# A change to a kernel

A Trainium2 kernel in raw Bass. Each change is traced through the code before it is run; then its result is given, and at the end why.

## The inputs

From the reference program:

~~~python
D_MODEL = 1024
BATCH = 1
SEQ = 512
DEPTH = 2
CHUNK = 64
Q_BLOCK = 128
EPS = 1e-6
ML_HEADS = 4
ML_HD = 256
ML_W = ML_HEADS * ML_HD
ML_CONV = 4
GLA_HEADS = 4
GLA_DK = 64
GLA_DV = 128
GLA_WK = GLA_HEADS * GLA_DK
GLA_W = GLA_HEADS * GLA_DV
GLA_RANK = 16
GLA_TAU = 16.0
DSA_HEADS = 4
DSA_HD = 128
DSA_W = DSA_HEADS * DSA_HD
IDX_HEADS = 8
IDX_DIM = 64
TOPK_MAX = 256
REL_BUCKETS = 32
REL_MAX_DIST = 128
D_MIX = ML_W + GLA_W + DSA_W
COLUMN_LAYOUT = (
    ('ml_q', ML_W), ('ml_k', ML_W), ('ml_v', ML_W), ('ml_o', ML_W), ('ml_z', ML_W),
    ('ml_i', ML_HEADS), ('ml_f', ML_HEADS),
    ('gla_q', GLA_WK), ('gla_k', GLA_WK), ('gla_v', GLA_W), ('gla_a', GLA_RANK), ('gla_r', GLA_W),
    ('dsa_q', DSA_W), ('dsa_k', DSA_W), ('dsa_v', DSA_W), ('dsa_z', DSA_W),
    ('idx_q', IDX_HEADS * IDX_DIM), ('idx_k', IDX_DIM), ('idx_w', IDX_HEADS),
)
N_IN = sum(width for _, width in COLUMN_LAYOUT)
DEPTH_2 = 1
RWKV_HEAD_DIM = 64
DECAY_LORA = 64
N_DIR = 2
def setup_inputs(seed=0):
    out = dict(first_inputs(seed))
    for name, value in second_inputs(seed + 1).items():
        if name != "x":
            out[name + "_2"] = value
    return out
def setup_inputs(seed=0):
    import zlib
    import numpy as np
    out = dict(_drawn_inputs(seed))
    spreads = {}
    factors = {'ml_conv_b': 6.492,
     'ml_b_i': 64.0,
     'ml_norm_g': 3.843,
     'gla_b_a': 8.0,
     'gla_norm_g': 6.122,
     'dsa_q_g': 8.0,
     'dsa_k_g': 8.0,
     'rel_bias': 5.349,
     'rwkv_w2_2': 22.35,
     'rwkv_a2_2': 8.0,
     'rwkv_k_k_2': 16.924,
     'rwkv_k_a_2': 3.056,
     'rwkv_ln_w_2': 15.224,
     'rwkv_ln_b_2': 64.0,
     'da_lq2_2': 3.403,
     'da_lk2_2': 6.97,
     'da_subln_w_2': 12.445,
     'norm_ple_2': 200.0,
     'da_lq1_2': 3.726,
     'da_lk1_2': 3.182,
     'norm_ffn_2': 3.507,
     'rwkv_r_k_2': 3.645}
    for name, (base, spread) in spreads.items():
        noise = np.random.default_rng([zlib.crc32(name.encode()), seed]).standard_normal(out[name].shape)
        drawn = base * np.exp(spread * noise) if base else spread * noise
        out[name] = jnp.asarray(drawn.astype(out[name].dtype))
    for name, factor in factors.items():
        out[name] = (out[name] * factor).astype(out[name].dtype)
    return out
~~~

## The kernel

This version passes the check below. Parts that the changes do not touch are left out, as marked.

~~~python
from contextlib import ExitStack, contextmanager
import math
import concourse.bass as bass
from concourse import mybir
F32 = mybir.dt.float32
F32R = mybir.dt.float32r
ALU = mybir.AluOpType
ACT = mybir.ActivationFunctionType
AX_X = mybir.AxisListType.X
P = 128
S = 512
T = S // P
# ... lines 13 to 15 left out
CHUNK = 64
PER_HEADS = 4
NCH = S // CHUNK
# ... lines 19 to 59 left out
        self.eng, self.sem, self.n = eng, sem, 0
    def op(self, ins):
        self.n += 1
        ins.then_inc(self.sem, 1)
# ... lines 64 to 102 left out
def product_stage(nc, m, weights, units, splits=(), all_first=False, side=None, banks=NB, norm=None, begun=None, ahead=(), late=(), held=(), stores=(), scaled=None, arrive=(), constants=()):
# ... lines 104 to 112 left out
    bank, before, last_in = [], [], {}
# ... lines 114 to 132 left out
    with stage(nc, *side.names, "loaded", "sq_ready", "pair_ready", "sum_ready", "norm_log", "rstd_ready", "xn_ready", "mm_ready", "granule_used", "act_evac", "dve_evac", "dve_own", "high_ready", "low_ready", "x_high", "late", "stored",
# ... lines 134 to 166 left out
        def _(pe):
# ... lines 168 to 176 left out
            for u, unit in enumerate(units):
                for n in range(unit["granules"]):
# ... lines 179 to 188 left out
                    half = len(order) // 2 if len(ops) > 1 else len(order)
# ... lines 190 to 221 left out
        def _(act):
            def high(g):
                if g >= loaded:
                    act.wait_ge(sem[f"raw{raw_of(g)}_loaded"], loads_of(g))
                act.activation(m.wh[:, split_of(g), :], m.raw[:, raw_of(g), :], ACT.Copy).then_inc(sem["high_ready"], 1)
# ... lines 227 to 233 left out
            for n, (x, h, l) in enumerate(splits[0:4] if scaled else ()):
                act.wait_ge(sem["xn_ready"], n + 1)
                act.activation(h, x, ACT.Copy).then_inc(sem["x_high"], 1)
# ... lines 237 to 241 left out
            if norm:
                act.wait_ge(sem["sum_ready"], 1)
                act.activation(m.tmp[:, 0, :], m.ps[:, banks - 1, :], ACT.Ln, bias=m.eps, scale=1.0 / D).then_inc(sem["norm_log"], 1)
                act.wait_ge(sem["norm_log"], 1)
                act.activation(m.tmp[:, 1, :], m.tmp[:, 0, :], ACT.Exp, scale=-0.5).then_inc(sem["rstd_ready"], 1)
            for n, (x, h, l) in enumerate(splits):
# ... lines 248 to 253 left out
                act.activation(h, x, ACT.Copy).then_inc(sem["x_high"], 1)
# ... lines 255 to 272 left out
        def _(pool):
            for dst, value in constants:
                pool.memset(dst, value).then_inc(sem["constants_set"], 1)
            for g in range(split, to_split):
# ... lines 277 to 279 left out
                pool.tensor_tensor(m.wl[:, split_of(g), :], m.raw[:, raw_of(g), :], m.wh[:, split_of(g), :].bitcast(F32),
                                   ALU.subtract).then_inc(sem["low_ready"], 1)
        @block.vector
        def _(dve):
# ... lines 284 to 297 left out
            if scaled:
                by, rstd, program = scaled
                lead = program(dve, sem)
                for n, (x, h, l) in enumerate(splits):
# ... lines 302 to 305 left out
                    if n:
                        x, h, l = splits[n - 1]
                        dve.wait_ge(sem["x_high"], n)
                        dve.tensor_tensor(l, x, h.bitcast(F32), ALU.subtract).then_inc(sem["x_low"], 1)
# ... lines 310 to 312 left out
                dve.tensor_tensor(l, x, h.bitcast(F32), ALU.subtract).then_inc(sem["x_low"], 1)
                for _ in lead:
                    pass
            for n, (x, h, l) in enumerate(() if scaled else splits):
# ... lines 317 to 319 left out
                dve.tensor_tensor(l, x, h.bitcast(F32), ALU.subtract).then_inc(sem["x_low"], 1)
# ... lines 321 to 435 left out
        own = Chain(dve, sem[own_n])
# ... lines 437 to 446 left out
def split_side(name, items):
    high, low = f"{name}_high", f"{name}_low"
    def scalar(act, sem):
        turn = 0
        for turn_at, ready, x, h, l in items:
# ... lines 452 to 456 left out
            act.activation(h, x, ACT.Copy).then_inc(sem[high], 1)
        yield
    def vector(dve, sem):
        turn = 0
        for n, (turn_at, ready, x, h, l) in enumerate(items):
# ... lines 462 to 465 left out
            dve.tensor_tensor(l, x, h.bitcast(F32), ALU.subtract).then_inc(sem[low], 1)
        yield
    return Side([high, low], lambda pe, sem: iter(()), scalar, vector)
def residual_side(m, name, bank, ends, counts, gain, xn, loads=0):
    sq, taken, total, log, rstd, done, high, low = (f"{name}_{n}" for n in ("sq", "taken", "sum", "log", "rstd", "xn", "high", "low"))
    acc, two = m.rs[:, 1, :], (m.tmp[:, 2, :], m.tmp[:, 3, :])
# ... lines 472 to 495 left out
    def last(act, sem):
# ... lines 497 to 502 left out
        for k in range(KD):
# ... lines 504 to 506 left out
            act.activation(m.x.high(k), xn[:, k, :], ACT.Copy).then_inc(sem[high], 1)
        yield
    def vector(dve, sem):
# ... lines 510 to 532 left out
        for k in range(KD):
# ... lines 534 to 536 left out
            dve.tensor_tensor(m.x.low(k), xn[:, k, :], m.x.high(k).bitcast(F32), ALU.subtract).then_inc(sem[low], 1)
        yield
    return Side([sq, taken, total, log, log + "_pair", rstd, done, high, low], tensor, scalar, vector), (ends[-1] + 1, last)
def scaled_side(m, name, bank, ends, counts, gain, xn, keep=None, loads=0):
    sq, taken, pair, total, log, rstd, done, high, low = (f"{name}_{n}" for n in ("sq", "taken", "pair", "sum", "log", "rstd", "xn", "high", "low"))
    acc, two = m.rs[:, 1, :], (m.tmp[:, 2, :], m.tmp[:, 3, :])
# ... lines 543 to 547 left out
    def scalar(act, sem):
        turn = 0
        for u in range(pairs):
# ... lines 551 to 558 left out
            for k in range(2 * u, 2 * u + 2):
                act.wait_ge(sem[done], k + 1)
                act.activation(m.x.high(k), xn[:, k % 4, :], ACT.Copy).then_inc(sem[high], 1)
# ... lines 562 to 567 left out
    def vector(dve, sem):
        turn = 0
        for u in range(pairs):
# ... lines 571 to 588 left out
            for k in range(2 * u, 2 * u + 2):
                dve.wait_ge(sem[high], k + 1)
                dve.tensor_tensor(m.x.low(k), xn[:, k % 4, :], m.x.high(k).bitcast(F32), ALU.subtract).then_inc(sem[low], 1)
# ... lines 592 to 598 left out
    acc, two = m.rs[:, 1, :], (m.tmp[:, 2, :], m.tmp[:, 3, :])
# ... lines 600 to 629 left out
        own = Chain(dve, sem["embed_own"])
# ... lines 631 to 673 left out
def distance_bias_side(m, banks, vec, loads):
    bucket, rel, flip, halves = m.bias_bucket, m.bias_rel, m.bias_flip, m.rs[0:4, 1:3, 0:320]
    def tensor(pe, sem):
# ... lines 677 to 684 left out
        for h in range(DSA_H):
            if h >= 2:
                pe.wait_ge(sem["flipped"], h - 1)
            pe.matmul(m.ps[:, banks[h % 2], :], flip, m.bias_toep[:, h, :], start=True, stop=True).then_inc(sem["flip_ready"], 1)
            if h == 1:
                yield from turns(2)
    def scalar(act, sem):
# ... lines 692 to 695 left out
        for a in range(2):
            act.activation(halves[:, a, :], m.ps[0:4, banks[a], 0:320], ACT.Copy).then_inc(sem["vec_copied"], 1)
        yield from turns(15)
        for h in range(DSA_H):
            act.wait_ge(sem["flip_ready"], h + 1)
            act.activation(m.bias_toep[:, h, :], m.ps[:, banks[h % 2], :], ACT.Copy).then_inc(sem["flipped"], 1)
# ... lines 702 to 712 left out
def mlstm_gates(m, bank, jobs_before_qk, dve_base=0):
# ... lines 714 to 716 left out
        own = Chain(dve, sem["gates_dve"])
# ... lines 718 to 726 left out
        own.op(dve.scalar_tensor_tensor(out=lf, in0=zf, scalar=0.0, in1=lf, op0=ALU.min, op1=ALU.subtract))
# ... lines 728 to 731 left out
        own.op(dve.scalar_tensor_tensor(out=u, in0=m.gate_i, scalar=m.c1("b_i", 1)[0:ML_H, :], in1=F,
                                        op0=ALU.add, op1=ALU.subtract))
# ... lines 734 to 741 left out
        own = Chain(act, sem["gates_act"])
        yield from turns(4)
        act.wait_ge(sem["z_ready"], 1)
        own.op(act.activation(lf, ab, ACT.Exp, scale=-1.0))
# ... lines 746 to 749 left out
        own.op(act.activation(em, em, ACT.Exp, scale=-1.0))
# ... lines 751 to 770 left out
        own = Chain(dve, sem["last_own"])
        own.op(dve.scalar_tensor_tensor(out=inv, in0=den, scalar=-1.0, in1=em, op0=ALU.mult, op1=ALU.max))
# ... lines 773 to 798 left out
def mlstm_stage(nc, m, ahead):
# ... lines 800 to 802 left out
    with stage(nc, "rows_ready", "qk_ready", "arg_ready", "exp_ready", "w_ready", "num_done", "pv_done", "num_copied",
# ... lines 804 to 812 left out
        def _(pool):
            for g in range(NSPLIT):
                pool.wait_ge(sem["high_ready"], g + 1)
                pool.tensor_tensor(m.wl[:, g, :], m.raw[:, g, :], m.wh[:, g, :].bitcast(F32), ALU.subtract).then_inc(sem["low_ready"], 1)
# ... lines 817 to 847 left out
        def _(act):
            def numerators(h):
                act.wait_ge(sem["num_done"], T * (h + 1))
                act.activation(m.yT[:, 2 * h:2 * h + 2, :], m.ps[:, 3:5, :], ACT.Copy).then_inc(sem["num_copied"], 1)
            for n, (h, j) in enumerate(steps):
                if n == 6:
                    act.wait_ge(sem["raw_loaded"], 16 * len(ahead))
                    for g in range(NSPLIT):
                        act.activation(m.wh[:, g, :], m.raw[:, g, :], ACT.Copy).then_inc(sem["high_ready"], 1)
# ... lines 857 to 863 left out
        def _(dve):
            own = Chain(dve, sem["dve_own"])
            def arguments(n):
# ... lines 867 to 872 left out
                dve.tensor_scalar(a, m.ps[:, (0, 7)[h % 2], j * P:S], m.u_tok[:, j * ML_H + h:j * ML_H + h + 1], 0.0,
                                  ALU.subtract, ALU.max).then_inc(sem["arg_ready"], 1)
# ... lines 875 to 932 left out
def gla_side(m, banks, qkv_jobs, act_jobs):
# ... lines 934 to 936 left out
    A, B = (m.ps[:, b, :] for b in banks[0:2])
    o = [m.ps[:, b, :] for b in banks[2:6]]
    AB = (A, B)
    gn = m.c1("gla_norm", 4)
    def tensor(pe, sem):
# ... lines 942 to 952 left out
        def chunk_pair(r):
            for c in range(2 * r, min(2 * r + 2, NCH - 1)):
# ... lines 955 to 957 left out
        def chunk_sum(c):
# ... lines 959 to 963 left out
            for h in range(GLA_H):
                up, at = 64 * (h % 2), 256 * (c % 2) + (h // 2) * P
                ins = pe.matmul(B[up:up + 64, at:at + P], ktok[lo:lo + 64, h // 2, t * P + up:t * P + up + 64],
                                v[lo:lo + 64, t, h * P:(h + 1) * P], start=True, stop=True)
            ins.then_inc(sem["kv_ready"], 1)
        def read(c):
            pe.wait_ge(sem["state_ready"], c)
            for h in range(GLA_H):
                up = 64 * (h % 2)
                ins = pe.matmul(o[h][:, c * CHUNK:(c + 1) * CHUNK], state[up:up + 64, c % 4, h // 2, :],
                                q[up:up + 64, h // 2, c * CHUNK:(c + 1) * CHUNK], start=False, stop=(c == NCH - 1))
# ... lines 975 to 993 left out
        for r in range(1, NCH // 2):
# ... lines 995 to 998 left out
        read(NCH - 1)
# ... lines 1000 to 1007 left out
    def vector(dve, sem):
        own = Chain(dve, sem["gla_dve"])
# ... lines 1010 to 1016 left out
        for i in range(2):
            dve.wait_ge(sem["gla_log_ready"], i + 1)
            own.op(dve.scalar_tensor_tensor(out=z[:, i, :], in0=z[:, i, :], scalar=0.0, in1=ek[:, i, :],
                                            op0=ALU.min, op1=ALU.subtract))
# ... lines 1021 to 1035 left out
        for r in range(NCH // 2):
            dve.wait_ge(sem["kv_ready"], min(2 * r + 2, NCH - 1))
            for c in range(2 * r, min(2 * r + 2, NCH - 1)):
# ... lines 1039 to 1047 left out
                for a in range(2):
                    ins = dve.tensor_scalar(state[:, new, a, :], src[:, a, :], eq[:, a, c * CHUNK + 63:c * CHUNK + 64], None, ALU.mult)
# ... lines 1050 to 1060 left out
    def scalar(act, sem):
        own = Chain(act, sem["gla_act"])
# ... lines 1063 to 1076 left out
        for i in range(2):
            act.wait_ge(sem["gla_tr_ready"], i + 1)
            act.activation(ktok[:, i, :], AB[i], ACT.Copy).then_inc(sem["copied"], 1)
        yield from turns(6)
        act.wait_ge(sem["read_done"], NCH - 1)
# ... lines 1082 to 1104 left out
        own.op(dve.scalar_tensor_tensor(out=x, in0=x, scalar=(qg if i < DSA_H else kg), in1=rstd, op0=ALU.mult, op1=ALU.mult))
# ... lines 1106 to 1110 left out
def index_side(m, banks, turn_bank, start, base=0, constants_in=0):
    off = m.dsa_off
    steps = [(t, h) for t in range(1, T) for h in range(IDX_H)]
    R = len(banks)
    def tensor(pe, sem):
# ... lines 1116 to 1125 left out
        for n, (t, h) in enumerate(steps):
# ... lines 1127 to 1129 left out
            pe.matmul(m.ps[:, banks[n % R], 0:(t + 1) * P], m.idx_q[lo:lo + 64, h // 2, t * P:(t + 1) * P],
# ... lines 1131 to 1133 left out
    def scalar(act, sem):
        yield from turns(start)
        for n, (t, h) in enumerate(steps):
# ... lines 1137 to 1139 left out
            act.activation(m.tmp[:, n % 4, 0:(t + 1) * P], m.ps[:, banks[n % R], 0:(t + 1) * P], ACT.Relu).then_inc(sem["relu_ready"], 1)
            if n % R == R - 1:
                yield
    def vector(dve, sem):
        own = Chain(dve, sem["idx_own"])
        own.op(dve.memset(off[:, 0, 0:P], 0.0))
        own.wait()
        own.op(dve.memset(off[0:CHUNK, 0, CHUNK:P], OFF))
# ... lines 1148 to 1165 left out
        for t in range(1, T):
            own.op(dve.memset(off[0:CHUNK, t, (t + 1) * P - CHUNK:(t + 1) * P], NEVER))
        own.wait()
    return Side(["weights_turned", "weights_copied", "idx_ready", "relu_ready", "taken", "idx_own"], tensor, scalar, vector)
def topk_side(m):
    off = m.dsa_off
    def vector(dve, sem):
        own = Chain(dve, sem["topk_own"])
        yield
        sc = [off[:, t, 0:(t + 1) * P] for t in range(T)]
        at = [0] * T
        for r8 in range(TOPK // 8):
            for t in range(1, T):
                dve.wait_ge(sem["topk_own"], at[t])
                own.op(dve.max(m.top8[:, t, :], sc[t]))
                at[t] = own.n
            for t in range(1, T):
                dve.wait_ge(sem["topk_own"], at[t])
                own.op(dve.match_replace(sc[t], m.top8[:, t, :], sc[t], GONE))
                at[t] = own.n
# ... lines 1186 to 1192 left out
def dsa_side(m, banks):
    q, k, v, off = m.dsa_q, m.dsa_k, m.dsa_v, m.dsa_off
    sbank, tbank, obank = (m.ps[:, b, :] for b in banks)
# ... lines 1196 to 1230 left out
        own = Chain(dve, sem["dsa_own"])
# ... lines 1232 to 1264 left out
    def scalar(act, sem):
        for g in range(N + 3):
# ... lines 1267 to 1276 left out
            if 0 <= n:
# ... lines 1278 to 1282 left out
                act.activation(m.probT[:, 0:t + 1, t * P:(t + 1) * P], src, ACT.Copy).then_inc(sem["tr_copied"], 1)
# ... lines 1284 to 1300 left out
        own.op(dve.scalar_tensor_tensor(out=o[:, 1:S], in0=ps[:, 0:S - 1], scalar=mp[:, i:i + 1], in1=o[:, 1:S],
                                        op0=ALU.mult, op1=ALU.add))
# ... lines 1303 to 1306 left out
def rwkv_keys_side(m, banks, base=0):
# ... lines 1308 to 1312 left out
    def vector(dve, sem):
        own = Chain(dve, sem["keys_own"])
        yield from turns(3)
        for d, (sg, a, cum, ex, ex_in, ex_neg) in enumerate(temps):
# ... lines 1317 to 1319 left out
            if d == 0:
                dve.tensor_tensor(ex, cum, sg, ALU.subtract).then_inc(sem["first_ex_ready"], 1)
            else:
                total = chunked(cum)[:, :, CHUNK - 1:CHUNK].broadcast_to([P, NCH, CHUNK])
                own.op(dve.tensor_tensor(chunked(ex), total, chunked(cum), ALU.subtract))
# ... lines 1325 to 1331 left out
        for i in range(4):
            dve.wait_ge(sem["keys_sum"], i + 1)
            dve.tensor_scalar(m.tmp[:, i, :], m.ps[:, banks[i], :], 1e-24, None, ALU.max).then_inc(sem["clamped"], 1)
# ... lines 1335 to 1351 left out
        for d, (sg, a, cum, ex, ex_in, ex_neg) in enumerate(temps):
# ... lines 1353 to 1358 left out
            last = CHUNK - 1 if d == 0 else 0
# ... lines 1360 to 1365 left out
    def scalar(act, sem):
# ... lines 1367 to 1371 left out
        for n in range(4):
            act.wait_ge(sem["lora_ready"], n + 1)
            act.activation(temps[n % 2][n // 2], m.ps[:, banks[n], :], ACT.Sigmoid,
# ... lines 1375 to 1393 left out
        for t in range(T):
            act.wait_ge(sem["values_turned"], t + 1)
            act.activation(m.rw_vtok[:, t, :], m.ps[:, banks[t], :], ACT.Copy).then_inc(sem["values_done"], 1)
        yield
    def tensor(pe, sem):
# ... lines 1399 to 1401 left out
        for n in range(4):
            w2, x, rows = (("w2", m.rw_u[:, 12, :]), ("a2", m.rw_u[:, 13, :]))[n // 2] + (HALF[n % 2],)
            pe.matmul(m.ps[:, banks[n], :], m.c2(w2, 512)[rows, 0:P], x[rows, :], start=True, stop=True).then_inc(sem["lora_ready"], 1)
        yield from turns(9)
        pe.wait_ge(sem["first_sig_ready"], 4)
        for i in range(4):
            pe.wait_ge(sem["keys_sq"], i + 1)
            pe.matmul(m.ps[:, banks[i], :], m.halves, square[:, i, :], start=True, stop=True).then_inc(sem["keys_sum"], 1)
        yield from turns(9)
        pe.wait_ge(sem["dve_evac"], base + 12)
        for t in range(T):
            pe.wait_ge(sem["clamped"], t + 1)
            for i in range(4):
                ins = pe.transpose(m.ps[:, banks[t], i * P:(i + 1) * P], v[:, i, t * P:(t + 1) * P], m.ident)
            ins.then_inc(sem["values_turned"], 1)
    return Side(["kk0_ready", "keys_sq", "keys_sum", "keys_log", "inv_ready", "clamped", "keys_done", "values_turned",
                 "values_done", "lora_in", "lora_ready", "first_sig_ready", "first_ex_ready", "first_exp_ready", "keys_own"], tensor, scalar, vector)
HALF = (slice(0, 64), slice(64, 128))
RATE = math.exp(-0.5)
def chunked(x):
    return x.rearrange("p (c n) -> p c n", n=CHUNK)
def every(mask):
# ... lines 1424 to 1429 stand in the diff
        mats = m.rw_mats[:, 8 * d:8 * d + 8, :]
        self.AT, self.BT, self.M, self.MT, self.MbT, self.MkT, self.L, self.T1 = (mats[:, n, :] for n in range(8))
        self.nPZ = mats[:, 0:2, :].rearrange("p a (t n) -> p (a t) n", n=P)
        self.keys = m.rw_keys[d]
        self.kap, self.bet, self.kha = (self.keys[:, n, :] for n in range(3))
        self.rho = [self.keys[:, 3 + n, :] for n in range(2)]
        self.kap_rho = [self.keys[:, 0:4 + n:3 + n, :] for n in range(2)]
        tok = m.rw_tok[d]
# ... lines 1438 to 1440 left out
        self.kap_of, self.bet_of, self.kha_of = ((lambda i, n=n: first[n] if i == 0 else self.keys[:, n, :]) for n in range(3))
        self.rho_of = lambda i: first[3] if i == 0 else self.rho[i % 2]
        self.kap_rho_of = lambda i: m.rw_first_pair[d] if i == 0 else self.kap_rho[i % 2]
# ... lines 1444 to 1449 left out
        self.lev, self.levT = (f, b) if d == 0 else (b, f)
    def at(self, n):
        return n if self.d == 0 else NCH - 1 - n
    def state(self, m, n):
        c = self.at(0)
# ... lines 1455 to 1460 left out
def rwkv_stage(nc, m):
    ways = [Way(m, 0), Way(m, 1)]
    ch = chunked
    PER = 4
    names = ("at_ready", "bt_ready", "a_ready", "at_copied", "mb_masked", "bt_masked", "mk_masked", "bv_ready", "bv_copied",
             "lev_ready", "m_ready", "mt_ready", "t1_ready", "t1_copied", "x_ready", "xt_ready", "pz_ready", "pz_copied",
             "ry_ready", "ry_taken", "gh_ready", "gh_taken", "k_ready", "ex_ready", "exp_ready", "tok_ready")
    with stage(nc, "dve_own", "side_ready", "sig_ready", "gs_ready", "s_ready", "yi_ready", "yi_taken",
               *[f"{n}{d}" for d in range(2) for n in names]) as (block, sem):
        def side_before(i):
            return 10 * i
        @block.tensor
# ... lines 1473 to 1495 stand in the diff
                rows = HALF[d]
                if n:
                    pe.wait_ge(sem["sig_ready"], 4 * (i - 1) + n)
                pe.matmul(m.ps[:, 2, :], m.c2(w2, 512)[rows, i * P:(i + 1) * P], x[rows, :], start=True,
                          stop=True).then_inc(sem["side_ready"], 1)
            def turn(i, n):
                w, x = ways[n % 2], n // 2
                if n:
                    pe.wait_ge(sem[f"tok_ready{(n - 1) % 2}"], 3 * i + (n - 1) // 2 + 1)
                elif i + 1 < PER:
                    pe.wait_ge(sem["sig_ready"], 4 * (i + 1))
                for t in range(T):
                    ins = pe.transpose(m.ps[:, 2, t * P:(t + 1) * P], (w.kap_of, w.bet_of, w.kha_of)[x](i)[:, t * P:(t + 1) * P], m.ident)
                ins.then_inc(sem["side_ready"], 1)
            def walk(i, n):
# ... lines 1511 to 1515 left out
                for w in ways:
                    x = place(w.at(n))
                    for hh in range(2):
                        lo = 256 + 128 * (n % 2) + 64 * w.d
                        ins = pe.matmul(m.ps[HALF[hh], 6, lo:lo + 64], w.g[HALF[hh], x:x + 64], w.state(m, n)[HALF[hh], :],
                                        start=True, stop=True)
                ins.then_inc(sem["gs_ready"], 1)
            def walk_out(i):
# ... lines 1524 to 1526 left out
                for n in range(1, NCH):
                    for w in ways:
                        c = w.at(n)
                        for hh in range(2):
                            ins = pe.matmul(m.ps[HALF[hh], 6, c * 64:c * 64 + 64], w.state(m, n)[HALF[hh], :],
                                            w.rho[i % 2][HALF[hh], c * 64:c * 64 + 64], start=(n == 1 and w.d == 0),
                                            stop=(n == NCH - 1 and w.d == 1))
# ... lines 1534 to 1541 left out
                if i and slot < 6:
                    if slot == 0:
                        pe.wait_ge(sem["bv_copied1"], i + 1)
                    walk(i - 1, slot + 1)
                if i and slot == 7:
                    walk_out(i - 1)
            for i in range(PER):
                for w in ways:
# ... lines 1550 to 1556 stand in the diff
                        pe.wait_ge(sem[f"ry_taken{w.d}"], 2 * i)
                    within(w, (2, 3), w.kha_of(i), w.kap_rho_of(i), 2).then_inc(sem[f"bt_ready{w.d}"], 1)
# ... lines 1559 to 1564 stand in the diff
                    pe.wait_ge(sem[f"mk_masked{w.d}"], i + 1)
                    for x in range(NCH):
                        cols, v = slice(64 * x, 64 * x + 64), i * P + 64 * (x // T)
                        for p in range(2):
                            ins = pe.matmul(bank(w, 2)[HALF[p], cols], w.BT[HALF[p], cols], m.rw_vtok[HALF[p], x % T, v:v + 64],
                                            start=True, stop=True)
                    ins.then_inc(sem[f"bv_ready{w.d}"], 1)
                for n in range(1, LAST + 1):
# ... lines 1573 to 1586 stand in the diff
                    pe.wait_ge(sem[f"bv_copied{w.d}"], i + 1)
                    pe.wait_ge(sem[f"tok_ready{w.d}"], 3 * i + 1)
                    for x in range(NCH):
                        for p in range(2):
                            ins = pe.matmul(m.ps[HALF[p], w.bank + x // T, (x % T) * P:(x % T) * P + P],
                                            w.MT[HALF[p], 64 * x:64 * x + 64], w.cat[HALF[p], x, :], start=True, stop=True)
                    ins.then_inc(sem[f"pz_ready{w.d}"], 1)
                for w in ways:
# ... lines 1595 to 1597 left out
                    elif i:
                        pe.wait_ge(sem["yi_taken"], i)
                    for t in range(T):
                        for p, hh in QUADS:
                            pe.matmul(m.ps[HALF[hh], w.bank + 2 + p, t * 64:t * 64 + 64], w.nPZ[HALF[p], T * hh + t, 0:64],
                                      w.MbT[HALF[p], 256 * hh + 64 * t:256 * hh + 64 * t + 64], start=True, stop=True)
                    for t in range(T):
                        for p, hh in QUADS:
                            pe.matmul(m.ps[HALF[hh], w.bank + 2 + p, 256 + t * 64:320 + t * 64],
                                      m.rw_vtok[HALF[p], t, i * P + 64 * hh:i * P + 64 * hh + 64],
                                      w.MkT[HALF[p], 256 * hh + 64 * t:256 * hh + 64 * t + 64], start=True, stop=False)
                        for p, hh in QUADS:
                            ins = pe.matmul(m.ps[HALF[hh], w.bank + 2 + p, 256 + t * 64:320 + t * 64],
                                            w.nPZ[HALF[p], T * hh + t, 64:P],
                                            w.MbT[HALF[p], 256 * hh + 64 * t:256 * hh + 64 * t + 64], start=False, stop=True)
                    ins.then_inc(sem[f"ry_ready{w.d}"], 1)
                for w in ways:
                    pe.wait_ge(sem[f"tok_ready{w.d}"], 3 * i + 3)
                    for t in range(T):
                        for p, hh in QUADS:
                            pe.matmul(m.ps[HALF[hh], w.bank + p, t * 64:t * 64 + 64], w.nPZ[HALF[p], T * hh + t, 0:64],
                                      w.bet_t[HALF[p], t, HALF[hh]], start=True, stop=True)
                    for t in range(T):
                        for p, hh in QUADS:
                            pe.matmul(m.ps[HALF[hh], w.bank + p, 256 + t * 64:320 + t * 64], w.kha_t[HALF[p], t, HALF[hh]],
                                      m.rw_vtok[HALF[p], t, i * P + 64 * hh:i * P + 64 * hh + 64], start=True, stop=False)
                        for p, hh in QUADS:
                            ins = pe.matmul(m.ps[HALF[hh], w.bank + p, 256 + t * 64:320 + t * 64], w.bet_t[HALF[p], t, HALF[hh]],
                                            w.nPZ[HALF[p], T * hh + t, 64:P], start=False, stop=True)
                    ins.then_inc(sem[f"gh_ready{w.d}"], 1)
        @block.scalar
        def _(act):
# ... lines 1630 to 1639 left out
            def turned(i, n):
# ... lines 1641 to 1648 left out
                act.activation(dst, src, ACT.Copy).then_inc(sem[f"tok_ready{w.d}"], 1)
# ... lines 1650 to 1657 left out
            for i in range(PER):
                for w in ways:
                    act.wait_ge(sem[f"at_ready{w.d}"], i + 1)
                    at = m.ps[:, w.bank:w.bank + 2, :].rearrange("p a (t x n) -> p (a t) x n", x=2, n=64)
                    act.activation(ch(w.AT), at[:, :, 0, :], ACT.Copy).then_inc(sem[f"at_copied{w.d}"], 1)
                for w in ways:
                    act.wait_ge(sem[f"bv_ready{w.d}"], i + 1)
                    act.activation(w.cat[:, :, 64:P], ch(m.ps[:, w.bank + 2, :]), ACT.Copy).then_inc(sem[f"bv_copied{w.d}"], 1)
                for n in range(1, LAST + 1):
                    for w in ways:
# ... lines 1668 to 1674 stand in the diff
                    act.wait_ge(sem[f"pz_ready{w.d}"], i + 1)
                    act.activation(w.nPZ, m.ps[:, w.bank:w.bank + 2, :].rearrange("p a (t n) -> p (a t) n", n=P), ACT.Copy,
                                   scale=-1.0).then_inc(sem[f"pz_copied{w.d}"], 1)
        @block.gpsimd
        def _(pool):
            for i in range(PER):
                for n in range(1, LAST + 1):
                    for w in ways:
                        if n == 1:
                            pool.wait_ge(sem[f"at_copied{w.d}"], i + 1)
                        else:
                            pool.wait_ge(sem[f"t1_ready{w.d}"], LAST * i + n - 1)
                        pool.tensor_tensor(ch(w.L), ch(w.AT), every(w.lev[:, n * 64:n * 64 + 64]),
                                           ALU.mult).then_inc(sem[f"lev_ready{w.d}"], 1)
        @block.vector
        def _(dve):
            own = Chain(dve, sem["dve_own"])
            eye = every(m.eye64)
            def sums(i, w):
# ... lines 1694 to 1698 left out
                if w.d == 0:
                    dve.tensor_tensor(w.sg, w.cum, w.sg, ALU.subtract).then_inc(sem["ex_ready0"], 1)
                else:
                    total = ch(w.cum)[:, :, CHUNK - 1:CHUNK].broadcast_to([P, NCH, CHUNK])
                    own.op(dve.tensor_tensor(ch(w.ex), total, ch(w.cum), ALU.subtract))
# ... lines 1704 to 1712 left out
            def keys(i, w):
# ... lines 1714 to 1720 left out
                last = CHUNK - 1 if w.d == 0 else 0
                own.op(dve.tensor_copy(m.rw_el[:, i % 2, w.d, :], ch(w.ex_in)[:, :, last]))
# ... lines 1723 to 1725 left out
            def walk(i, n):
                dve.wait_ge(sem["gs_ready"], 6 * i + n)
                for w in ways:
                    c = w.at(n)
# ... lines 1730 to 1747 left out
            for i in range(PER):
                for w in ways:
                    first = m.ps[:, w.bank:w.bank + 2, :].rearrange("p a (t x n) -> p (a t) x n", x=2, n=64)
                    dve.wait_ge(sem[f"at_copied{w.d}"], i + 1)
                    dve.tensor_tensor(ch(w.MbT), first[:, :, 1, :], every(w.incl), ALU.mult).then_inc(sem[f"mb_masked{w.d}"], 1)
                for w in ways:
                    second = m.ps[:, w.bank + 2:w.bank + 4, :].rearrange("p a (t x n) -> p (a t) x n", x=2, n=64)
                    dve.wait_ge(sem[f"bt_ready{w.d}"], i + 1)
# ... lines 1756 to 1765 stand in the diff
                    dve.tensor_tensor(ch(w.MT), eye, ch(w.MT), ALU.subtract).then_inc(sem[f"mt_ready{w.d}"], 1)
                for n in range(1, LAST + 1):
                    beside(i, 2 * n - 2)
                    for w in ways:
# ... lines 1770 to 1776 stand in the diff
                    beside(i, 2 * n - 1)
                if i + 1 < PER:
                    dve.wait_ge(sem["tok_ready0"], 3 * i + 3)
                    dve.wait_ge(sem["tok_ready1"], 3 * i + 3)
                    for w in ways:
                        keys(i + 1, w)
                for w in ways:
                    both = m.ps[:, w.bank + 2:w.bank + 4, :].rearrange("q p (y t n) -> q y p t n", y=2, n=64)
                    rho, y = (x.rearrange("q (t p n) -> q p t n", p=2, n=64) for x in (w.rho_of(i), m.rw_y[:, i, :]))
                    to = w.rho[i % 2] if i + 1 < PER else m.rw_last_rho[:, w.d, :]
                    to = to.rearrange("q (t p n) -> q p t n", p=2, n=64)
                    dve.wait_ge(sem[f"ry_ready{w.d}"], i + 1)
                    dve.tensor_tensor(to, rho, both[:, 0, :, :, :], ALU.add).then_inc(sem[f"ry_taken{w.d}"], 1)
# ... lines 1790 to 1804 left out
def rwkv_finish_side(m, bank):
# ... lines 1806 to 1809 left out
    def tensor(pe, sem):
        def walk(n):
            if n > 1:
                pe.wait_ge(sem["s_ready"], 2 * (n - 1))
            for w in ways:
                x = place(w.at(n))
                for hh in range(2):
                    lo = 256 + 128 * (n % 2) + 64 * w.d
                    ins = pe.matmul(small[HALF[hh], lo:lo + 64], w.g[HALF[hh], x:x + 64], w.state(m, n)[HALF[hh], :],
# ... lines 1819 to 1822 left out
        for n in range(4, NCH - 1):
# ... lines 1824 to 1826 left out
        pe.wait_ge(sem["s_ready"], 2 * (NCH - 2))
        for n in range(1, NCH):
            for w in ways:
                c = w.at(n)
                for hh in range(2):
                    ins = pe.matmul(small[HALF[hh], c * 64:c * 64 + 64], w.state(m, n)[HALF[hh], :],
                                    m.rw_last_rho[HALF[hh], w.d, c * 64:c * 64 + 64], start=(n == 1 and w.d == 0),
                                    stop=(n == NCH - 1 and w.d == 1))
# ... lines 1835 to 1869 left out
    def vector(dve, sem):
        own = Chain(dve, sem["finish_own"])
        for n in range(1, NCH - 1):
            yield
            if n == NCH - 2:
# ... lines 1875 to 1877 left out
            for w in ways:
                c = w.at(n)
# ... lines 1880 to 1915 left out
def diff_side(m, banks, qk_jobs):
# ... lines 1917 to 1919 left out
    sbank = [m.ps[:, b, :] for b in banks[0:2]]
    tbank, obank = m.ps[:, banks[2], :], m.ps[:, banks[3], :]
# ... lines 1922 to 1973 left out
    def scalar(act, sem):
# ... lines 1975 to 1978 left out
        for g in range(END):
# ... lines 1980 to 1988 left out
            if 0 <= n < N:
# ... lines 1990 to 1993 left out
                act.activation(m.probT[:, :, t * P:(t + 1) * P], by_tile(tbank), ACT.Copy).then_inc(sem["tr_copied"], 1)
# ... lines 1995 to 2007 left out
    def vector(dve, sem):
        own = Chain(dve, sem["diff_own"])
# ... lines 2010 to 2026 left out
        own.op(dve.tensor_tensor(nlam, m.cols[:, 11:12], m.cols[:, 12:13], ALU.subtract))
# ... lines 2028 to 2030 left out
        def low(h):
            dve.tensor_tensor(m.da_parts.low(h), m.da_y[:, h, :], m.da_parts.high(h).bitcast(F32),
                              ALU.subtract).then_inc(sem["da_parts"], 1)
        for g in range(END):
# ... lines 2035 to 2070 left out
            if g == N - 1:
                for i in range(4):
                    dve.tensor_tensor(m.rw_parts.low(i), m.rw_y[:, i, :], m.rw_parts.high(i).bitcast(F32),
                                      ALU.subtract).then_inc(sem["rw_parts"], 1)
# ... lines 2075 to 2093 left out
def build(nc, w_first, w_second, small1, small2, consts, rel, xT, pT, vec_scratch, out, tap=None):
    m = Memory()
    STAGES[0] = 0
    with ExitStack() as ctx:
# ... lines 2098 to 2100 left out
        at = nc.sbuf_base
        work = sb("work", [P, WORK, S])
        def parts(name, first, tiles):
            t = nc.alloc_sbuf_tensor_at(name, [P, tiles, S], F32R, offset=at + first * S * 4)
# ... lines 2105 to 2107 left out
        two = "p (g a) n -> p g (a n)"
# ... lines 2109 to 2124 left out
        m.cols = sb("cols", [P, 32])
# ... lines 2126 to 2129 left out
        m.ps = ctx.enter_context(nc.psum_tensor("ps", [P, 8, S], F32))
# ... lines 2131 to 2143 left out
        m.rows = arena[:, 38:44, :]
# ... lines 2145 to 2203 left out
        def gates_out(e, ps):
            e.activation(m.idx_w_rows, ps[96:104, :], ACT.Copy, scale=IDX_H ** -0.5 * 64 ** -0.5)
            e.activation(m.gate_i, ps[0:4, :], ACT.Copy)
            e.activation(m.gate_a, ps[64:80, :], ACT.Copy)
            return e.activation(m.gate_f, ps[32:36, :], ACT.Copy)
# ... lines 2209 to 2224 left out
        def second_and_next(layer, after, weights_after, gain, xn, loads, side_after, keep=None):
# ... lines 2226 to 2235 left out
            for u in silu_gate:
                u["banks"] = 2
            cols += silu_gate
            at, jobs, gated = granules(cols), sum(len(u["jobs"]) for u in cols), count(cols, "dve")
# ... lines 2240 to 2245 left out
            dsa = [(at - 8 + 2 * k if k < 3 else at + 1, [("o_taken", DSA_H)] + ([("read_done", NCH - 1)] if k == 3 else []), 12 + k) for k in range(4)]
            mixed = [(at - 6 + 2 * (k // 2), [("dve_evac", gated - 8 + k + 1)], k) for k in range(3)]
            mixed += [(at, [("dve_evac", gated - 8 + k + 1), ("mm_ready", jobs)], k) for k in range(3, 8)]
            mixed += [(at + 2, [("gla_out", k + 1)], 8 + k) for k in range(4)]
# ... lines 2250 to 2252 left out
            end = at + granules(outs)
            ends = [at + 4 * n + 3 for n in range(4)]
# ... lines 2255 to 2260 left out
            else:
                late = [(at, ("low_ready", 1), *loads[0]), (end - 8, ("gla_out", GLA_H), *loads[1]), (end + 4, ("mm_ready", jobs + KD), *loads[2])]
# ... lines 2263 to 2266 left out
            product_stage(nc, m, second_weights(layer) + weights_after, both + after, banks=4, begun=0, late=late, held=[last] if keep is None else (),
# ... lines 2268 to 2284 left out
        product_stage(nc, m, weights, units, splits=into(m.normed, m.x), side=together(distances, first_sides(constants_in=len(bias_in))), banks=4,
# ... lines 2286 to 2307 left out
        def gated_add(f):
            total, g = m.da_gates[:, f, :], m.da_gates[:, 8 + f, :]
            def go(e, ps, own):
# ... lines 2311 to 2316 left out
                return e.tensor_tensor(m.merged.low(f), total, m.merged.high(f).bitcast(F32), ALU.subtract)
            return dict(dve=go)
        cols = features(m.x, lambda i: arena[:, i, :], 8, copy_to) + tokens(m.x, m.da_v, 2)
# ... lines 2320 to 2334 left out
        def relu2(f):
            h, high, low = m.hid[:, f, :], m.hidden.high(f), m.hidden.low(f)
            def square_in_parts(e, ps, own):
# ... lines 2338 to 2342 left out
                return e.tensor_tensor(low, h, high.bitcast(F32), ALU.subtract)
            return dict(act=lambda e, ps: e.activation(h, ps, ACT.Relu), dve=square_in_parts)
        ffn = []
        for half in range(2):
# ... lines 2347 to 2379 left out
def lay_out(inputs):
# ... lines 2381 to 2385 left out
        for at, lo, hi in cols:
            out[:, at:at + hi - lo] = w[:, lo:hi]
        return out.reshape(KD, P, 256).transpose(1, 0, 2).reshape(P, SLOT)
    def rows(w, kt, lo, width):
# ... lines 2390 to 2393 left out
    at = 0
# ... lines 2395 to 2465 left out
    same = (p // CHUNK) == (x // CHUNK)
# ... lines 2467 to 2474 left out
    row, col = np.arange(P)[:, None] % CHUNK, np.arange(CHUNK)[None, :]
# ... lines 2476 to 2493 left out
    for half in range(2):
# ... lines 2495 to 2516 left out
~~~

## The check

Each version is built for the chip and then run in the instruction-level simulator with its race detector on. The run must end, and the outputs must be finite and agree with the reference within bounds. A version can fail by a data race, a semaphore race, a deadlock, NaN or inf, wrong values, a read of memory that it has not written, or a refusal by the build. The simulator fills memory that was never written with NaN and refuses most reads of bytes that still belong to an earlier tile. The race detector takes semaphore waits and drains, with what follows from them, as order. Queue order serves between TensorE's matmuls and transposes, except in the row-tile case below; on another engine it does not order a compute instruction's write after an earlier compute instruction's read, whatever the distance. It also counts as data races, when nothing orders them, two engines on one PSUM bank and 32-partition quadrant, reads included; two matmuls from different row tiles of one tiling mode into one bank and quadrant; and two Pool instructions in which different Q7 cores both read or both write the same 16 partitions, the cores being counted from each operand's start partition. A wait on an engine's compute instruction covers its earlier compute instructions. Most reads of SBUF or PSUM bytes last written under another tensor's name are refused, padding included.

## Change 1, to the kernel above

~~~diff
--- before.py
+++ after.py
@@ -1424,6 +1424,10 @@
     return mask.rearrange("p (a n) -> p a n", a=1).broadcast_to([P, NCH, CHUNK])
 QUADS = ((0, 0), (1, 1), (0, 1), (1, 0))
 LAST = 5
+def by_turns(x):
+    return x.rearrange("q (j a n) -> q a j n", a=2, n=CHUNK)
+def two_banks(m, w):
+    return m.ps[:, w.bank:w.bank + 2, 0:256].rearrange("q a (j n) -> q a j n", n=CHUNK)
 class Way:
     def __init__(self, m, d):
         self.d, self.bank = d, 4 * d
@@ -1473,23 +1477,42 @@
         def _(pe):
             def bank(w, n):
                 return m.ps[:, w.bank + n, :]
-            def within(w, banks, lhsT, rhs, cols):
+            def within(w, banks, lhsT, rhs, cols, crossed=False):
                 for t in range(T):
                     for p, hh in QUADS:
                         c = 2 * t + p
                         cs, at = slice(c * 64, c * 64 + 64), t * P
-                        if cols == 2:
+                        if cols == 2 and crossed and t % 2:
+                            for part, half in ((0, HALF[1 - p]), (1, HALF[p])):
+                                ins = pe.matmul(m.ps[half, w.bank + banks[hh], at + 64 * part:at + 64 * part + 64], lhsT[HALF[hh], cs],
+                                                rhs[HALF[hh], part, cs], start=True, stop=True)
+                        elif cols == 2:
                             out = m.ps[HALF[p], w.bank + banks[hh], at:at + P].rearrange("p (a n) -> p a n", a=2)
                             ins = pe.matmul(out, lhsT[HALF[hh], cs], rhs[HALF[hh], :, cs], start=True, stop=True)
                         else:
-                            ins = pe.matmul(m.ps[HALF[p], w.bank + banks[hh], at:at + 64], lhsT[HALF[hh], cs], rhs[HALF[hh], cs],
+                            ins = pe.matmul(m.ps[HALF[p ^ (t % 2)], w.bank + banks[hh], at:at + 64], lhsT[HALF[hh], cs], rhs[HALF[hh], cs],
                                             start=True, stop=True)
                 return ins
-            def product(w, out, lhsT, rhs):
+            def straight(w, banks, lhsT, rhs):
+                for t in range(1, T, 2):
+                    for p, hh in QUADS:
+                        c, at = 2 * t + p, t * P + 64
+                        cs = slice(c * 64, c * 64 + 64)
+                        ins = pe.matmul(m.ps[HALF[p], w.bank + banks[hh], at:at + 64], lhsT[HALF[hh], cs], rhs[HALF[hh], cs],
+                                        start=True, stop=True)
+                return ins
+            def product(w, lhsT, rhs, crossed_in=0, crossed_out=0):
+                for x in range(NCH):
+                    cols, to = slice(64 * x, 64 * x + 64), slice(64 * (x // 2), 64 * (x // 2) + 64)
+                    for p in range(2):
+                        rows, out = HALF[p ^ (crossed_in * x % 2)], m.ps[HALF[p ^ (crossed_out * x % 2)], w.bank + x % 2, to]
+                        ins = pe.matmul(out, lhsT[rows, cols], rhs[rows, cols], start=True, stop=True)
+                return ins
+            def transposed(w):
                 for x in range(NCH):
                     cols = slice(64 * x, 64 * x + 64)
                     for p in range(2):
-                        ins = pe.matmul(out[HALF[p], cols], lhsT[HALF[p], cols], rhs[HALF[p], cols], start=True, stop=True)
+                        ins = pe.matmul(bank(w, 3)[HALF[p], cols], w.T1[HALF[p], cols], w.MT[HALF[p], cols], start=True, stop=True)
                 return ins
             def lora(i, n):
                 w2, x, d = (("w2", m.rw_u[:, 12, :]), ("a2", m.rw_u[:, 13, :]))[n // 2] + (n % 2,)
@@ -1550,7 +1573,7 @@
                     if i:
                         pe.wait_ge(sem[f"k_ready{w.d}"], 4 * i - 1)
                         pe.wait_ge(sem[f"gh_taken{w.d}"], 2 * i)
-                    within(w, (0, 1), w.bet_of(i), w.kap_rho_of(i), 2).then_inc(sem[f"at_ready{w.d}"], 1)
+                    within(w, (0, 1), w.bet_of(i), w.kap_rho_of(i), 2, crossed=True).then_inc(sem[f"at_ready{w.d}"], 1)
                 for w in ways:
                     if i:
                         pe.wait_ge(sem[f"k_ready{w.d}"], 4 * i)
@@ -1559,6 +1582,7 @@
                 for w in ways:
                     pe.wait_ge(sem[f"at_copied{w.d}"], i + 1)
                     pe.wait_ge(sem[f"mb_masked{w.d}"], i + 1)
+                    straight(w, (0, 1), w.bet_of(i), w.kap_of(i))
                     within(w, (0, 1), w.kap_of(i), w.bet_of(i), 1).then_inc(sem[f"a_ready{w.d}"], 1)
                 for w in ways:
                     pe.wait_ge(sem[f"bt_masked{w.d}"], i + 1)
@@ -1573,14 +1597,14 @@
                     for w in ways:
                         pe.wait_ge(sem[f"lev_ready{w.d}"], LAST * i + n)
                         pe.wait_ge(sem[f"m_ready{w.d}"], LAST * i + n)
-                        product(w, bank(w, 0), w.L, w.M).then_inc(sem[f"t1_ready{w.d}"], 1)
+                        product(w, w.L, w.M, crossed_in=1).then_inc(sem[f"t1_ready{w.d}"], 1)
                     beside(i, 2 * n - 2)
                     for w in ways:
                         pe.wait_ge(sem[f"t1_copied{w.d}"], LAST * i + n)
                         pe.wait_ge(sem[f"mt_ready{w.d}"], (LAST + 1) * i + n)
                         if n < LAST:
-                            product(w, bank(w, 1), w.MT, w.T1).then_inc(sem[f"x_ready{w.d}"], 1)
-                        product(w, bank(w, 3), w.T1, w.MT).then_inc(sem[f"xt_ready{w.d}"], 1)
+                            product(w, w.MT, w.T1, crossed_out=1).then_inc(sem[f"x_ready{w.d}"], 1)
+                        transposed(w).then_inc(sem[f"xt_ready{w.d}"], 1)
                     beside(i, 2 * n - 1)
                 for w in ways:
                     pe.wait_ge(sem[f"mt_ready{w.d}"], (LAST + 1) * (i + 1))
@@ -1668,7 +1692,7 @@
                         act.wait_ge(sem[f"t1_ready{w.d}"], LAST * i + n)
                         if n > 1:
                             act.wait_ge(sem[f"xt_ready{w.d}"], LAST * i + n - 1)
-                        act.activation(w.T1, m.ps[:, w.bank, :], ACT.Copy).then_inc(sem[f"t1_copied{w.d}"], 1)
+                        act.activation(by_turns(w.T1), two_banks(m, w), ACT.Copy).then_inc(sem[f"t1_copied{w.d}"], 1)
                     beside(i, 2 * n - 2)
                     beside(i, 2 * n - 1)
                 for w in ways:
@@ -1756,10 +1780,12 @@
                     dve.tensor_tensor(ch(w.BT), second[:, :, 0, :], every(w.strict), ALU.mult).then_inc(sem[f"bt_masked{w.d}"], 1)
                     dve.tensor_tensor(ch(w.MkT), second[:, :, 1, :], every(w.incl), ALU.mult).then_inc(sem[f"mk_masked{w.d}"], 1)
                 for w in ways:
-                    own.op(dve.tensor_tensor(ch(w.MT), ch(w.AT), every(w.lev[:, 0:64]), ALU.mult))
+                    some = every(w.lev[:, 0:64])[:, 0:4, :]
+                    own.op(dve.tensor_tensor(ch(w.MT)[:, 0:NCH:2, :], ch(w.AT)[:, 0:NCH:2, :], some, ALU.mult))
                     a = m.ps[:, w.bank:w.bank + 2, :].rearrange("p a (t x n) -> p (a t) x n", x=2, n=64)
                     dve.wait_ge(sem[f"a_ready{w.d}"], i + 1)
                     own.op(dve.tensor_tensor(ch(w.M), a[:, :, 0, :], every(w.levT[:, 0:64]), ALU.mult))
+                    own.op(dve.tensor_tensor(ch(w.MT)[:, 1:NCH:2, :], a[:, 1:NCH:2, 1, :], some, ALU.mult))
                 for w in ways:
                     own.wait()
                     dve.tensor_tensor(ch(w.M), eye, ch(w.M), ALU.subtract).then_inc(sem[f"m_ready{w.d}"], 1)
@@ -1770,7 +1796,7 @@
                         if n < LAST:
                             dve.wait_ge(sem[f"x_ready{w.d}"], (LAST - 1) * i + n)
                             dve.wait_ge(sem[f"m_ready{w.d}"], LAST * i + n)
-                            dve.tensor_tensor(w.M, w.M, m.ps[:, w.bank + 1, :], ALU.subtract).then_inc(sem[f"m_ready{w.d}"], 1)
+                            dve.tensor_tensor(by_turns(w.M), by_turns(w.M), two_banks(m, w), ALU.subtract).then_inc(sem[f"m_ready{w.d}"], 1)
                         dve.wait_ge(sem[f"xt_ready{w.d}"], LAST * i + n)
                         dve.wait_ge(sem[f"mt_ready{w.d}"], (LAST + 1) * i + n)
                         dve.tensor_tensor(w.MT, w.MT, m.ps[:, w.bank + 3, :], ALU.subtract).then_inc(sem[f"mt_ready{w.d}"], 1)
~~~

### Trace

1. Hunks in order.
 - `by_turns` views a [P,512] tile as [q, a=2, j=4, n=64] with block x=2j+a; `two_banks` views banks w.bank and w.bank+1, columns 0:256, the same way.
 - `within` gains `crossed`, and its one-column form writes half `p ^ (t % 2)`.
 - `straight` is new: banks 0 and 1 of the way, odd t, columns t*P+64.
 - `product` now writes two banks by block parity; `transposed` writes bank 3.
 - The at call passes `crossed=True`, and `straight` runs before the a product.
 - T1 and X calls pass `crossed_in` and `crossed_out`.
 - ScalarE copies T1 through the two views.
 - DVE builds MT in two halves, and subtracts X from M through the views.

2. Block numbering. The PSUM view is `p a (t x n) -> p (a t) x n`, so block = 4*hh + t and its parity is t%2. Chunk c=2t+p normally sits on half p.
 In at, t=0, p=0, hh=0 uses the old form, half 0. At t=1, p=0, part 0 goes to `HALF[1 - p]` = half 1, columns 128:192, and part 1 (rho) to half 0, columns 192:256. For p=1 the halves swap, so all 128 partitions are written for both parts. At t=3 the columns are 384:448 and 448:512.
 So AT is crossed for odd blocks, while MbT, made from part 1, stays straight. That matches its later readers, which take MbT by `HALF[p]`.

3. Does M match? The a product writes `HALF[p ^ (t % 2)]`, so M is crossed for odd blocks. L is AT times the mask, crossed alike. Masks: `row, col = np.arange(P)[:, None] % CHUNK` suggests the same rows for both halves; the lines that build lev from it are left out. The same mask is already shared by the chunks in both halves and by all blocks through `every`, and no chunk-specific mask would fit that.

4. T1 numerically. `crossed_in * x % 2` parses as (crossed_in*x)%2.
 x=0: rows p, output half p, bank 0, columns 0:64. x=1: rows 1-p for L and M together, output half p, bank 1, columns 0:64. x=7: rows 1-p, bank 1, columns 192:256. Rows 1-p hold chunk p for odd x, so T1 leaves PSUM straight.
 `by_turns(w.T1)` puts bank a, slot j at block 2j+a: x=7 is a=1, j=3. Correct.

5. X and its transpose. X = MT^T T1 reads rows p of both, which needs MT straight. It writes odd x to half 1-p in bank 1, and M's subtraction takes it in the crossed place. `transposed` uses T1 and MT by half p into bank 3 at 64x, matched by the unchanged whole-row subtraction.

6. Is MT straight for odd blocks? AT cannot serve there, so `straight` recomputes `bet_of` against `kap_of`, which is part 0 of at, with output on half p, slot x=1, for t=1 and 3. DVE reads `a[:, 1:NCH:2, 1, :]`: blocks 1,3,5,7, exactly those written. Even blocks come from `ch(w.AT)[:, 0:NCH:2, :]`, uncrossed. Each of the three operands has shape [P,4,64]. The eye subtraction then covers all eight.
 For i=0, `kap_of` gives `first[0]` while at read `rw_first_pair`. Their filling is left out, but the a product already uses `kap_of(0)` as A's factor against the same at result, so both must hold kap.

7. Could `straight` overwrite rho results still being read? PE first passes at_copied i+1 and `mb_masked` i+1, so the ScalarE and DVE reads of banks 0 and 1 are over. `a_ready` sits on the last a matmul, after `straight` in PE order; the skill's TensorE page says matmuls complete in program order. That single semaphore therefore covers both products.

8. Row tiles. at, straight and a send rows hh only to bank hh, whichever half is written, including the split matmuls.
 T1: bank 0 half q comes from rows q; bank 1 half q from rows 1-q. X: bank 0 half q from rows q; bank 1 half 1-p from rows p, hence half q from rows 1-q. Each instruction group keeps one row tile per bank and half. Bank 3 half p comes from rows p.
 Transitions change the mapping. a to T1: bank 0 half 1 moves from rows 0 to rows 1, but `m_ready` LAST*i+1 follows DVE's wait on a_ready. T1(5) to pz: bank 1 half 0 moves from rows 1 to rows 0, but PE waited `t1_copied` LAST*i+5 before `transposed`, so T1(5) had finished. X(4) was covered by `m_ready` at T1(5). The next head's at waits gh_taken and k_ready.

9. PSUM sharing, now that T1 and X occupy both banks.
 First trip, i=0, n=1: T1 waits m_ready ≥ 1. That increment comes after `own.wait()`, with the added MT operation already issued through `own.op`, so DVE's last read of a is done. ScalarE reads at t1_ready ≥ 1; PE writes X only after t1_copied ≥ 1; DVE reads at x_ready ≥ 1 and gives m_ready 2.
 Middle trip, i=1, n=3: T1 needs m_ready 8, meaning X(2) was read; X needs t1_copied 8.
 Last, i=3, n=5: T1 needs m_ready 20 = 3*5+1+4; no X follows. ScalarE and DVE never hold banks 0 and 1 together.
 Counts per head stay m_ready 5, x_ready 4, mt_ready 6.

10. Side work. lora and turn write bank 2, walk writes bank 6; none touches 0, 1, 4 or 5.

11. SBUF hazards. T1's overwrite waits xt_ready n-1, whose matmuls follow X on PE. The M overwrite waits x_ready n, issued after T1(n)'s matmuls that read M. Reading AT on DVE stays long before nPZ is written, since pz needs mt_ready 6. `straight` reads kap and bet before a_ready, ahead of keys(i+1).
 MT's odd write follows its even one on disjoint bytes; both are waited before the eye subtraction.

12. Legality. The views have three free dimensions, like the rho addition's `q p t n` operands already on DVE. Each DVE instruction has at most one PSUM tensor input. Every matmul output is 64 columns or a 2x64 block in one bank, fp32. `every(...)[:, 0:4, :]` merely narrows a broadcast. No call to the old `product` signature is visible.

13. Deadlock? The a product needs only mb_masked and at_copied, both produced before DVE waits a_ready. No cycle arises.

14. Weighing: layouts agree end to end, each changed row-tile mapping is separated by a wait, and the two shared banks alternate under semaphores. The riskiest access is X overwriting bank 0 where T1 was, closed by `pe.wait_ge(sem[f"t1_copied{w.d}"], LAST * i + n)`. The forecast is a pass, the remaining doubt lying in left-out mask and first-head tiles.

Verdict before the run: it passes the check (chance of passing: 90 in 100).

### Result

The version passed the check. It also gave the right result on a Trainium2 chip.

## Why change 1 passed

A near version failed with a data race:

~~~text
PsumBankConflict: PSUM bank conflict (core 0): PE WRITE(ps) and the earlier PE WRITE(ps) both use PSUM bank 0, partitions 0-31, and nothing orders them: the earlier instruction is PE instruction #6275 and engine PE is only synchronized with PE instructions through #6242. PSUM collision: two Tensor Engine matmuls from different row tiles (stationary operands at SBUF partitions 0 and 64, tiling mode 64x64) write the same PSUM bank quadrant (partitions 0-63 and 0-63) without ordering. The PE array runs different row tiles of one tiling mode concurrently; on trn2 this is NRT error 1004 (PSUM_COLLISION) at 4 or more fp32 columns per matmul and silently wrong sums at 1-2 columns.
[cut]
~~~

From that version to this one:

~~~diff
--- before.py
+++ after.py
@@ -1425,4 +1425,8 @@
 QUADS = ((0, 0), (1, 1), (0, 1), (1, 0))
 LAST = 5
+def by_turns(x):
+    return x.rearrange("q (j a n) -> q a j n", a=2, n=CHUNK)
+def two_banks(m, w):
+    return m.ps[:, w.bank:w.bank + 2, 0:256].rearrange("q a (j n) -> q a j n", n=CHUNK)
 class Way:
     def __init__(self, m, d):
@@ -1498,10 +1502,16 @@
                                         start=True, stop=True)
                 return ins
-            def product(out, lhsT, rhs, crossed_in=0, crossed_out=0):
+            def product(w, lhsT, rhs, crossed_in=0, crossed_out=0):
+                for x in range(NCH):
+                    cols, to = slice(64 * x, 64 * x + 64), slice(64 * (x // 2), 64 * (x // 2) + 64)
+                    for p in range(2):
+                        rows, out = HALF[p ^ (crossed_in * x % 2)], m.ps[HALF[p ^ (crossed_out * x % 2)], w.bank + x % 2, to]
+                        ins = pe.matmul(out, lhsT[rows, cols], rhs[rows, cols], start=True, stop=True)
+                return ins
+            def transposed(w):
                 for x in range(NCH):
                     cols = slice(64 * x, 64 * x + 64)
                     for p in range(2):
-                        rows, to = HALF[p ^ (crossed_in * x % 2)], HALF[p ^ (crossed_out * x % 2)]
-                        ins = pe.matmul(out[to, cols], lhsT[rows, cols], rhs[rows, cols], start=True, stop=True)
+                        ins = pe.matmul(bank(w, 3)[HALF[p], cols], w.T1[HALF[p], cols], w.MT[HALF[p], cols], start=True, stop=True)
                 return ins
             def lora(i, n):
@@ -1588,5 +1598,5 @@
                         pe.wait_ge(sem[f"lev_ready{w.d}"], LAST * i + n)
                         pe.wait_ge(sem[f"m_ready{w.d}"], LAST * i + n)
-                        product(bank(w, 0), w.L, w.M, crossed_in=1).then_inc(sem[f"t1_ready{w.d}"], 1)
+                        product(w, w.L, w.M, crossed_in=1).then_inc(sem[f"t1_ready{w.d}"], 1)
                     beside(i, 2 * n - 2)
                     for w in ways:
@@ -1594,6 +1604,6 @@
                         pe.wait_ge(sem[f"mt_ready{w.d}"], (LAST + 1) * i + n)
                         if n < LAST:
-                            product(bank(w, 1), w.MT, w.T1, crossed_out=1).then_inc(sem[f"x_ready{w.d}"], 1)
-                        product(bank(w, 3), w.T1, w.MT).then_inc(sem[f"xt_ready{w.d}"], 1)
+                            product(w, w.MT, w.T1, crossed_out=1).then_inc(sem[f"x_ready{w.d}"], 1)
+                        transposed(w).then_inc(sem[f"xt_ready{w.d}"], 1)
                     beside(i, 2 * n - 1)
                 for w in ways:
@@ -1683,5 +1693,5 @@
                         if n > 1:
                             act.wait_ge(sem[f"xt_ready{w.d}"], LAST * i + n - 1)
-                        act.activation(w.T1, m.ps[:, w.bank, :], ACT.Copy).then_inc(sem[f"t1_copied{w.d}"], 1)
+                        act.activation(by_turns(w.T1), two_banks(m, w), ACT.Copy).then_inc(sem[f"t1_copied{w.d}"], 1)
                     beside(i, 2 * n - 2)
                     beside(i, 2 * n - 1)
@@ -1787,5 +1797,5 @@
                             dve.wait_ge(sem[f"x_ready{w.d}"], (LAST - 1) * i + n)
                             dve.wait_ge(sem[f"m_ready{w.d}"], LAST * i + n)
-                            dve.tensor_tensor(w.M, w.M, m.ps[:, w.bank + 1, :], ALU.subtract).then_inc(sem[f"m_ready{w.d}"], 1)
+                            dve.tensor_tensor(by_turns(w.M), by_turns(w.M), two_banks(m, w), ALU.subtract).then_inc(sem[f"m_ready{w.d}"], 1)
                         dve.wait_ge(sem[f"xt_ready{w.d}"], LAST * i + n)
                         dve.wait_ge(sem[f"mt_ready{w.d}"], (LAST + 1) * i + n)
~~~

The easiest place to break is T1, because `crossed_in` makes odd blocks read the other row half. In the near version `product(bank(w, 0), w.L, w.M, crossed_in=1)` put all eight blocks in one bank. With x=0, p=0, rows 0-63 write partitions 0-63 of bank 0. With x=1, p=1, `HALF[p ^ (crossed_in * x % 2)]` is again rows 0-63, but p=0 takes rows 64-127 into partitions 0-63 of the same bank. The message names these tiles: stationary operands at partitions 0 and 64, both outputs at partitions 0-63, bank 0. The pair is likely x=0, p=0 and x=1, p=0.

The deciding rule is in the message and on the skill's PSUM page: different row tiles of one tiling mode may not write one bank and quadrant unordered. PE queue order does not help there.

Here `w.bank + x % 2` splits the blocks by parity. In bank 0, half q takes only rows q; in bank 1, half q takes only rows 1-q. X has the same map, since its odd blocks read rows p and write half 1-p. The near version's X, all in bank 1, had the same mixture.

The views `two_banks` and `by_turns` return slot j of bank a to block 2j+a. `m_ready` and `t1_copied` order T1 and X in the shared banks.

The trace in hindsight. The forecast was right. Step 8 decided it: it works out the row tile for each bank and half in T1 and X, and the waits where the map changes. Steps 4 and 9 support it with the views and with m_ready 8 and 20 and t1_copied 8, which recount correctly. Steps 3 and 6 rested partly on left-out lines, namely how `lev` is built and how `rw_first_pair` is filled. The right values in the simulator and on the chip settle both doubts for the tested inputs.

To carry over. When a TensorE product starts reading one row half and writing the other for some blocks, list the row tile for each bank and 32-partition quadrant. Blocks with different row tiles of one tiling mode need separate banks or quadrants, or a wait or an explicit drain between them, and every reader must follow the new placement.
